# A change to a kernel

A Trainium2 kernel in raw Bass. Each change is traced through the code before it is run; then its result is given, and at the end why.

## The inputs

From the reference program:

~~~python
D_MODEL = 1024
BATCH = 1
SEQ = 1024
DEPTH = 1
DEC_BATCH = 8
DEC_SEQ = 1
PAST_LEN = 4096
PAGE_SIZE = 128
HEAD_DIM = 64
D_ATTN = D_MODEL // 2
N_HEADS = D_ATTN // HEAD_DIM
D_CONV = D_MODEL - D_ATTN
CONV_WIDTH = 3
WIN_KEYS = 128
DILATIONS = (1, 4, 16)
MAX_WINDOW = WIN_KEYS * max(DILATIONS)
N_GROUPS = 4
EXPERTS_PER_GROUP = 8
N_EXPERTS = N_GROUPS * EXPERTS_PER_GROUP
TOP_K = 2
D_EXPERT = D_MODEL // 2
MOE_BLOCK = 128
EPS = 1e-6
NEG = -1e30
kernel_name = 'hymba_dilated_shortconv_hmoe_step'
_drawn_inputs = setup_inputs
def setup_inputs(seed: int = 0) -> dict:
    key = jax.random.key(seed)
    ks = jax.random.split(key, 20)
    w_buf = min(MAX_WINDOW, PAST_LEN)
    def nrm(k, shape, scale):
        return jax.random.normal(k, shape, jnp.float32) * scale
    def gain(k, shape):
        return 1.0 + 0.01 * jax.random.normal(k, shape, jnp.float32)
    return {
        'x_prompt': nrm(ks[0], (BATCH, SEQ, D_MODEL), 1.0),
        'x_sample': nrm(ks[1], (DEC_BATCH, DEC_SEQ, D_MODEL), 1.0),
        'cache_k': nrm(ks[2], (DEPTH, DEC_BATCH, w_buf, N_HEADS, HEAD_DIM), 1.0),
        'cache_v': nrm(ks[3], (DEPTH, DEC_BATCH, w_buf, N_HEADS, HEAD_DIM), 1.0),
        'state_conv': nrm(ks[4], (DEPTH, DEC_BATCH, CONV_WIDTH - 1, D_CONV), 1.0),
        'norm_mix': gain(ks[5], (DEPTH, D_MODEL)),
        'w_in': nrm(ks[6], (DEPTH, D_MODEL, 3 * D_ATTN + 3 * D_CONV), D_MODEL ** -0.5),
        'conv_w': nrm(ks[7], (DEPTH, CONV_WIDTH, D_CONV), CONV_WIDTH ** -0.5),
        'norm_out_attn': gain(ks[8], (DEPTH, D_ATTN)),
        'norm_out_conv': gain(ks[9], (DEPTH, D_CONV)),
        'w_out': nrm(ks[10], (DEPTH, D_MODEL, D_MODEL), D_MODEL ** -0.5),
        'norm_ffn': gain(ks[11], (DEPTH, D_MODEL)),
        'w_router_group': nrm(ks[12], (DEPTH, D_MODEL, N_GROUPS), D_MODEL ** -0.5),
        'b_router_group': nrm(ks[13], (DEPTH, N_GROUPS), 0.01),
        'w_router_expert': nrm(ks[14], (DEPTH, D_MODEL, N_EXPERTS), D_MODEL ** -0.5),
        'b_router_expert': nrm(ks[15], (DEPTH, N_EXPERTS), 0.01),
        'w_gate': nrm(ks[16], (DEPTH, N_EXPERTS, D_MODEL, D_EXPERT), D_MODEL ** -0.5),
        'w_up': nrm(ks[17], (DEPTH, N_EXPERTS, D_MODEL, D_EXPERT), D_MODEL ** -0.5),
        'w_down': nrm(ks[18], (DEPTH, N_EXPERTS, D_EXPERT, D_MODEL), D_EXPERT ** -0.5),
        'norm_final': gain(ks[19], (D_MODEL,)),
    }
def setup_inputs(seed=0):
    import zlib
    import numpy as np
    out = dict(_drawn_inputs(seed))
    spreads = {}
    factors = {'norm_mix': 2.959,
     'norm_out_attn': 4.3,
     'norm_out_conv': 4.614,
     'norm_ffn': 3.223,
     'b_router_group': 8.0,
     'b_router_expert': 4.92,
     'norm_final': 5.648}
    for name, (base, spread) in spreads.items():
        noise = np.random.default_rng([zlib.crc32(name.encode()), seed]).standard_normal(out[name].shape)
        drawn = base * np.exp(spread * noise) if base else spread * noise
        out[name] = __import__('jax').numpy.asarray(drawn.astype(out[name].dtype))
    for name, factor in factors.items():
        out[name] = (out[name] * factor).astype(out[name].dtype)
    return out
~~~

## The kernel

This version passes the check below. Parts that the changes do not touch are left out, as marked.

~~~python
from contextlib import ExitStack
import numpy as np
import concourse.bass as bass
from concourse import mybir
F32 = mybir.dt.float32
F32R = mybir.dt.float32r
I32 = mybir.dt.int32
ALU = mybir.AluOpType
ACT = mybir.ActivationFunctionType
X = mybir.AxisListType.X
P = 128
D = 1024
KD = D // P
SEQ = 1024
NS = 8
NTOK = SEQ + NS
NT = SEQ // P + 1
NQ = SEQ // P
H = 8
DH = 64
DA = H * DH
MA = DA // P
# ... lines 23 to 37 left out
NEG = -1e30
# ... lines 39 to 41 left out
def constants():
# ... lines 43 to 49 left out
    dist = p + (SEQ - P) - np.arange(SEQ)[None, :]
    count = sum(((dist >= 0) & (dist % d == 0) & (dist <= d * WIN)).astype(np.int32) for d in DIL)
    amask = np.where(count > 0, np.log(np.maximum(count, 1)), NEG).astype(np.float32)
    smask = np.full((NS, NS, H), NEG, np.float32)
    smask[np.arange(NS), np.arange(NS)] = np.log(len(DIL))
    return const, amask, smask.reshape(NS, NS * H)
# ... lines 56 to 58 left out
def program(nc, a):
    with ExitStack() as ctx:
        def sb(name, shape, dt=F32):
            return ctx.enter_context(nc.sbuf_tensor(name, shape, dt))
        def sem(name):
            return ctx.enter_context(nc.semaphore(name))
        base = -(-nc.sbuf_base // 32) * 32
        def at(name, offset, shape, dt=F32):
            return nc.alloc_sbuf_tensor_at(name, [P] + list(shape), dt, offset=base + offset)[:]
        class Pack:
            def __init__(self, start, end):
                self.next, self.end = start, end
            def __call__(self, name, shape, dt=F32):
                t = at(name, self.next, shape, dt)
# ... lines 73 to 77 left out
        QT, CT, MISC, WOUT = 145408, 161920, 178432, 79872
        keep = Pack(0, XRES)
        cst = keep("cst", [4 * P + 2 * NT + 1])
        gout = keep("gout", [KD])
        cw = keep("cw", [MA, CONV])
        cstate = keep("cstate", [MA, 2, NS])
        uout = keep("uout", [MA, NS + 2])
        SROW = keep.next
        srow = keep("srow", [3, DA])[0:NS]
        stat = keep("stat", [96])
# ... lines 88 to 90 left out
        oexp = keep("oexp", [OVER + 1], I32)
        gi_s = keep("gi_s", [1], I32)[0:SLOTS]
        si_s = keep("si_s", [1], I32)[0:SLOTS]
        ident, ramp = cst[:, 0:P], cst[:, P:2 * P]
        before, ones = cst[:, 2 * P:3 * P], cst[:, 3 * P:4 * P]
        tokv = cst[:, 4 * P:4 * P + NT]
# ... lines 97 to 104 stand in the diff
        NXT, NXN = 4, 3
        pack = Pack(XRES, WEI)
        xt = [pack(f"x_tile{s}", [D]) for s in range(NXT)]
        xn = [pack(f"xn{s}", [D]) for s in range(NXN)]
        gmix = pack("gmix", [D])
        junk = pack("junk", [D])
        pack = Pack(XRES, WEI)
        kT = pack("kT", [MA, NTOK])
        v = pack("v", [NQ, DA])
        pack = Pack(WEI, QT)
        h_hi = pack("h_hi", [KD, NTOK], F32R)
        h_lo = pack("h_lo", [KD, NTOK], F32R)
        w_raw = [pack(f"w_raw{s}", [KD, P]) for s in range(3)]
        w_hi = [pack(f"w_hi{s}", [KD, P], F32R) for s in range(2)]
        w_lo = [pack(f"w_lo{s}", [KD, P], F32R) for s in range(2)]
        own = pack("own", [DA])[0:NS]
        own_sum = pack("own_sum", [H])[0:NS]
        qT = at("qT", QT, [MA, NTOK])
        cT = at("cT", CT, [MA, NTOK])
        kn = at("kn", CT, [NQ, DA])
        pack = Pack(MISC, END)
# ... lines 126 to 128 left out
        z = pack("z", [NTOK])
        vT = [pack("vT0", [NTOK]), at("vT1", cc_at, [NTOK])]
        kv = pack("kv", [2, len(DIL) * DA])
        sscore = pack("sscore", [len(DIL) + 1, NS * H])
        sprob = pack("sprob", [3 * P + NS])[0:64]
# ... lines 134 to 143 stand in the diff
        xres = at("xres", XRES, [NT, D])
        pack = Pack(WEI + 16384, WOUT)
        a_hi = [pack(f"a_hi{s}", [2 * MA, P], F32R) for s in range(2)]
        a_lo = [pack(f"a_lo{s}", [2 * MA, P], F32R) for s in range(2)]
        pack = Pack(MISC, END)
        sq = [pack(f"sq{s}", [2 * MA, P]) for s in range(2)]
        sqs = [pack(f"sq_sum{s}", [2, P]) for s in range(2)]
        h2 = [pack(f"h2_{s}", [D]) for s in range(2)]
        h2T = [pack(f"h2T{s}", [KD, P]) for s in range(2)]
        gffn = pack("gffn", [D])
        wr = pack("wr", [KD, NGRP + NE])
        rbias = pack("rbias", [NGRP + NE])
        lg = pack("lg", [NT, NGRP + NE])
        rt = Pack(MISC, TMP)
# ... lines 158 to 162 left out
        r_le, r_eq8, r_oh, r_le2 = (rt(f"rl{i}", [NT, EPG]) for i in range(4))
# ... lines 164 to 176 left out
        wg = [at(f"w_gate{s}", unit(u), [KD, DE]) for s, u in enumerate((0, 3))]
        wu = [at(f"w_up{s}", unit(u), [KD, DE]) for s, u in enumerate((1, 5))]
        wd = [at(f"w_down{s}", unit(u), [DE // P, D]) for s, u in enumerate((4, 6))]
        wg_lo = [at(f"w_gate_lo{s}", unit(u), [KD, DE], F32R) for s, u in enumerate((0, 3))]
        wu_lo = [at(f"w_up_lo{s}", unit(u), [KD, DE], F32R) for s, u in enumerate((1, 5))]
        wd_lo = [at(f"w_down_lo{s}", unit(u), [DE // P, D], F32R) for s, u in enumerate((4, 6))]
        wg_hi = at("w_gate_hi", unit(2), [KD, DE], F32R)
        wu_hi = at("w_up_hi", unit(7), [KD, DE], F32R)
        wd_hi = at("w_down_hi", unit(8), [DE // P, D], F32R)
        pack = Pack(TMP, END)
        xg = pack("x_rows", [D])[0:SLOTS]
        xT_hi = pack("xT_hi", [KD, SLOTS], F32R)
        xT_lo = pack("xT_lo", [KD, SLOTS], F32R)
        sg = pack("silu_gate", [DE])[0:SLOTS]
        ysb = pack("y_rows", [D])[0:SLOTS]
        pack = Pack(SROW, SROW + 12 * DA)
# ... lines 193 to 196 left out
        pack = Pack(WEI, QT)
        yt = [pack(f"y_tile{s}", [2, D]) for s in range(NY)]
        ot = [pack(f"out_tile{s}", [D]) for s in range(NO)]
        gfin = pack("gfin", [D])
        fjunk = pack("fjunk", [D])
        psum = ctx.enter_context(nc.psum_tensor("psum", [P, 8 * 512], F32))
        def bank(b, n=1):
            return psum[:, 512 * b:512 * (b + n)]
        h2_d = nc.dram_tensor("h2_rows", [NTOK, D], F32, kind="Internal").ap()
        y_d = nc.dram_tensor("y_rows", [2 * NTOK, D], F32, kind="Internal").ap()
# ... lines 207 to 239 left out
        spv_ready = sem("spv_ready")
        s_attn = sem("s_attn")
        s_ready = sem("s_ready")
        masked = sem("masked")
        exped = sem("exped")
# ... lines 245 to 254 stand in the diff
        a_ready = sem("a_ready")
        sq_ready = sem("sq_ready")
        sq_summed = sem("sq_summed")
        ssq_ready = sem("ssq_ready")
        std_ac_ready = sem("std_ac_ready")
# ... lines 260 to 279 left out
        class Flow:
            def __init__(self, tag):
                self.gate_in = [[sem(f"{tag}_gate_in{s}_{h}") for h in range(2)] for s in range(2)]
                self.up_in = [[sem(f"{tag}_up_in{s}_{h}") for h in range(2)] for s in range(2)]
                self.down_in = [[sem(f"{tag}_down_in{s}_{h}") for h in range(2)] for s in range(2)]
# ... lines 285 to 314 left out
        tiles = [("q", m) for m in range(MA)] + [("k", m) for m in range(MA)] + [("v", m) for m in range(MA)]
        for m in range(MA):
            tiles += [("c", m), ("u", m), ("b", m)]
        column = {"q": 0, "k": DA, "v": 2 * DA, "b": 3 * DA, "c": 3 * DA + 512, "u": 3 * DA + 1024}
# ... lines 319 to 322 left out
        for kind, m in tiles[1:]:
# ... lines 324 to 331 left out
            if (kind, m) == ("v", MA - 1):
                groups += [("kn", i, 0) for i in range(NQ)] + [("vn", MA - 1, j) for j in range(3)]
        number = {g: i for i, g in enumerate(groups)}
        taker = []
        taken = {"act": 0, "dve": 0}
        for i, g in enumerate(groups):
            e = "dve" if g[0] in "ubx" or (g[0] == "q" and i % 2) else "act"
            taken[e] += 1
            taker.append((e, taken[e]))
        def wait_emptied(eng, g):
            e, n = taker[g]
            eng.wait_ge(act_emptied if e == "act" else dve_emptied, n)
        def group_psum(g):
            return bank(g % 4)
        SCORE_AT = 5
        TURN_AT = SCORE_AT + NS
        VALUES_AT = len(tiles) - 6
# ... lines 349 to 364 stand in the diff
            def load_win(t):
                kind, m = tiles[t]
                c = column[kind] + m * P
                if t >= 3:
                    sp.wait_ge(w_ready, t - 2)
                sp.dma_start(w_raw[t % 3], a["w_in"][:, c:c + P].rearrange("(k p) n -> p k n", p=P)
                             ).then_inc(win_in[t % 3], 16)
            def load_x(t):
                if t >= NXT:
                    sp.wait_ge(xn_ready, t - NXT + 1)
                src = a["x_prompt"][t * P:(t + 1) * P, :] if t < NQ else a["x_sample"]
# ... lines 376 to 389 left out
            for t in range(3, len(tiles)):
                load_win(t)
                if tiles[t] == ("b", 1):
                    for m in range(MA):
# ... lines 394 to 397 left out
                    for i in range(NQ):
# ... lines 399 to 404 left out
            sp.dma_start(amask, a["amask"]).then_inc(mask_in, 16)
            sp.wait_ge(u_ready, MA)
# ... lines 407 to 410 left out
            for k in range(KD):
# ... lines 412 to 414 left out
            sp.dma_start(gffn, a["norm_ffn"].partition_broadcast(P)).then_inc(router_in, 16)
            sp.dma_start(wr, a["w_router"]).then_inc(router_in, 16)
            sp.dma_start(rbias, a["b_router"].partition_broadcast(P)).then_inc(router_in, 16)
            sp.wait_ge(v_out, 16)
            sp.wait_ge(pv_done, NSTEP)
# ... lines 420 to 426 stand in the diff
                for h in range(2):
                    sp.dma_start(half_of(wg[s], h), a["w_gate"][e * P:(e + 1) * P, h * HALF:(h + 1) * HALF]
                                 ).then_inc(f.gate_in[s][h], 16)
            def load_up(f, s, e):
                for h in range(2):
# ... lines 432 to 495 left out
        def _(pe):
            mm = nc.tensor.matmul
            pe.wait_ge(const_in, 16)
            def proj(g):
# ... lines 500 to 502 left out
                ps = group_psum(g)
# ... lines 504 to 541 left out
            def query_all_partitions(b):
# ... lines 543 to 546 left out
                mm(bank(4 + b % 2), ident[0:NS, b:b + 1].broadcast_to([NS, P]), srow[:, 0, :],
                   start=True, stop=True).then_inc(qb_ready, 1)
            def sample_scores_turned():
                pe.wait_ge(scored, NS + 1)
                ps = bank(6)[0:64, :]
                for r in range(3):
                    nc.tensor.transpose(ps[:, r * P:(r + 1) * P], sscore[:, r, :], ident)
                nc.tensor.transpose(ps[:, 3 * P:3 * P + NS], sscore[0:NS, 3, :], ident[0:NS, 0:NS]
                                    ).then_inc(sT_ready, 1)
            def sample_probs_turned():
                pe.wait_ge(sp_ready, 1)
                ps = bank(7)
                for r in range(3):
                    nc.tensor.transpose(ps[:, r * 64:(r + 1) * 64], sprob[:, r * P:(r + 1) * P], ident[0:64, 0:64])
                nc.tensor.transpose(ps[0:NS, 192:256], sprob[:, 3 * P:3 * P + NS], ident[0:64, 0:64]
                                    ).then_inc(spT_ready, 1)
            def sample_values(b):
                out = bank(4).rearrange("p (m c) -> p m c", m=8)
                if b == 0:
                    pe.wait_ge(spT_copied, 1)
                    for m in range(MA):
                        mm(out[:, m, :], srow[:, 2, m * P:(m + 1) * P], sprobT[0:NS, 3, :],
                           start=(m == 0), stop=False, skip_group_check=True)
                n = NS + b
                pe.wait_ge(kv_in[n % 2], 48 * (n // 2 + 1))
                for r in range(3):
                    for m in range(MA):
                        ins = mm(out[:, m, b * H:(b + 1) * H], kv[:, n % 2, r * DA + m * P:r * DA + (m + 1) * P],
                                 sprobT[:, r, b * H:(b + 1) * H], start=False, stop=(r == 2),
                                 skip_group_check=True)
# ... lines 577 to 580 left out
            for g, (kind, i, n) in enumerate(groups):
# ... lines 582 to 585 left out
                if SCORE_AT <= t < SCORE_AT + NS:
                    query_all_partitions(t - SCORE_AT)
                if t == TURN_AT:
                    sample_scores_turned()
                if t == TURN_AT + 4:
                    sample_probs_turned()
# ... lines 592 to 654 stand in the diff
                    pe.wait_ge(wo_ready, KD)
                pe.wait_ge(sq_summed, t + 1)
                if t:
                    pe.wait_ge(std_ac_ready, t)
                for c in range(2):
                    ins = mm(bank(6)[0:w, 2 * t + c:2 * t + c + 1], sqs[t % 2][:, c, 0:w], ones[:, 0:1],
# ... lines 661 to 663 left out
                for half in range(2):
                    for c in range(2):
                        g = 4 * t + 2 * half + c
                        if g >= 4:
                            pe.wait_ge(o_used, g - 3)
                        out = bank(2 * half + c)[0:w, :]
                        cols = slice(half * 512, (half + 1) * 512)
                        for m in range(c * MA, (c + 1) * MA):
                            first_m, last_m = m == c * MA, m == (c + 1) * MA - 1
                            hi, lo = a_hi[t % 2][:, m, :], a_lo[t % 2][:, m, :]
                            if w < P:
                                out = bank(2 * half + c)
                            mm(out, hi, wo_hi[:, m, cols], start=first_m, stop=False)
                            mm(out, lo, wo_hi[:, m, cols], start=False, stop=False)
                            ins = mm(out, hi, wo_lo[:, m, cols], start=False, stop=last_m)
                        ins.then_inc(o_ready, 1)
            def route(t):
# ... lines 681 to 684 left out
                for half in range(2):
                    if t >= 1:
                        pe.wait_ge(h2T_copied, 2 * t)
                    for c in range(4):
                        k = 4 * half + c
                        ins = nc.tensor.transpose(bank(4 + half)[:, c * w:(c + 1) * w],
                                                  h2[t % 2][0:w, k * P:(k + 1) * P], ident[0:w, 0:w])
# ... lines 692 to 696 left out
                for k in range(KD):
                    ins = mm(bank(7)[0:w, t * NR:(t + 1) * NR], h2T[t % 2][:, k, 0:w], wr[:, k, :],
                             start=(k == 0), stop=(k == KD - 1))
# ... lines 700 to 786 left out
        def unload_group(eng, copy, g):
            kind, i, n = groups[g]
            ps = group_psum(g)
# ... lines 790 to 803 left out
        def _(act):
            steps = [0]
            def step(ins):
                steps[0] += 1
                ins.then_inc(act_step, 1)
                act.wait_ge(act_step, steps[0])
            def square_sum(t):
                w = rows(t)
                act.wait_ge(x_in[t], 16)
                step(nc.scalar.activation(junk[0:w, :], xt[t % NXT][0:w, :], ACT.Square, accum_out=ssq_x[0:w, t:t + 1]))
                nc.scalar.activation(std_x[0:w, t:t + 1], ssq_x[0:w, t:t + 1], ACT.Sqrt, bias=eps[0:w, :],
                                     scale=1.0 / D).then_inc(std_ready, 1)
            def upper_weights(t):
# ... lines 817 to 820 left out
                nc.scalar.copy(w_hi[t % 2], w_raw[t % 3]).then_inc(w_hi_ready, 1)
# ... lines 822 to 825 left out
            for g, (kind, i, n) in enumerate(groups):
                if n == 0 and (kind, i) in tiles and tiles.index((kind, i)) + 1 < len(tiles):
                    upper_weights(tiles.index((kind, i)) + 1)
                if kind == "x":
                    w = rows(i)
                    act.wait_ge(group_done, g + 1)
                    nc.scalar.copy(h_hi[:, 4 * n:4 * n + 4, i * P:i * P + w],
# ... lines 833 to 836 left out
                if taker[g][0] == "act":
                    act.wait_ge(group_done, g + 1)
                    if kind == "q":
                        ins = nc.scalar.mul(qT[:, i, n * TC:(n + 1) * TC], group_psum(g)[:, 0:TC], DH ** -0.5)
                    elif kind == "c":
                        if i >= 1:
                            wait_emptied(act, number["u", i - 1, n])
                        else:
                            act.wait_ge(group_done, number["vn", MA - 1, 2] + 1)
                        ins = nc.scalar.copy(cc[:, n * TC:(n + 1) * TC], group_psum(g)[:, 0:TC])
                    else:
                        if kind == "v" and i >= 2:
                            act.wait_ge(group_done, number["vn", i - 2, 2] + 1)
                        ins = unload_group(act, nc.scalar.copy, g)
# ... lines 851 to 853 left out
                if tiles.index((kind, i)) == TURN_AT + 2:
                    act.wait_ge(smax_ready, 1)
                    nc.scalar.activation(sprob, bank(6)[0:64, 0:3 * P + NS], ACT.Exp, bias=sneg,
                                         accum_out=sl).then_inc(sexp_ready, 1)
                if tiles.index((kind, i)) == TURN_AT + 4:
                    act.wait_ge(spT_ready, 1)
                    nc.scalar.copy(sprobT[0:NS, 3, :], bank(7)[0:NS, 192:256])
# ... lines 861 to 904 stand in the diff
                cols = slice(t * P, t * P + w)
                nc.scalar.activation(sq[t % 2][:, 0:MA, 0:w], qT[:, :, cols], ACT.Square)
                nc.scalar.activation(sq[t % 2][:, MA:2 * MA, 0:w], cT[:, :, cols], ACT.Square).then_inc(sq_ready, 1)
                nc.scalar.copy(a_hi[t % 2][:, 0:MA, 0:w], qT[:, :, cols])
                nc.scalar.copy(a_hi[t % 2][:, MA:2 * MA, 0:w], cT[:, :, cols]).then_inc(a_hi_ready, 1)
            def roots(t):
# ... lines 911 to 914 left out
                nc.scalar.activation(std_ac[0:w, :], bank(6)[0:w, 2 * t:2 * t + 2], ACT.Sqrt, bias=eps[0:w, :],
                                     scale=1.0 / DA).then_inc(std_ac_ready, 1)
            def root_ffn(t):
# ... lines 918 to 923 left out
                step(nc.scalar.activation(h2[c][0:w, :], xres[0:w, t, :], ACT.Square, accum_out=ssq_f[0:w, c:c + 1]))
                nc.scalar.activation(std_f[0:w, c:c + 1], ssq_f[0:w, c:c + 1], ACT.Sqrt, bias=eps[0:w, :],
                                     scale=1.0 / D).then_inc(std_f_ready, 1)
            def copy_h2T(t):
                w = rows(t)
                for half in range(2):
                    act.wait_ge(h2T_ready, 2 * t + half + 1)
                    if t >= 2:
                        act.wait_ge(lg_ready, t - 1)
                    nc.scalar.copy(h2T[t % 2][:, 4 * half:4 * half + 4, 0:w],
                                   bank(4 + half)[:, 0:4 * w].rearrange("p (k t) -> p k t", k=4)
# ... lines 935 to 945 left out
            nc.scalar.activation(r_d, r_d, ACT.Exp).then_inc(gexp_ready, 1)
            act.wait_ge(vd_ready, 1)
            nc.scalar.activation(r_vd, r_vd, ACT.Exp).then_inc(vexp_ready, 1)
            def upper_rows(f, n):
                for half in range(2):
                    act.wait_ge(f.xT_ready, 2 * n + (half + 1))
                    nc.scalar.copy(xT_hi[:, 4 * half:4 * half + 4, :],
                                   bank(4 + half)[:, 0:4 * SLOTS].rearrange("p (k t) -> p k t", k=4)
                                   ).then_inc(f.xT_hi_done, 1)
            def upper_weight(dst, src, chunks, ready, landed, count):
                half = chunks // 2
                for c in range(2):
                    part = slice(c * half, (c + 1) * half)
                    act.wait_ge(landed[c], count)
                    nc.scalar.copy(dst[:, part, :], src[:, part, :]).then_inc(ready, 1)
# ... lines 961 to 969 left out
            def copy_y(f, n):
                act.wait_ge(f.y_done, n + 1)
                nc.scalar.copy(ysb, bank(2, 2)[0:SLOTS, :]).then_inc(f.y_out, 1)
# ... lines 973 to 1019 left out
            for t in range(NT):
# ... lines 1021 to 1026 left out
                nc.scalar.activation(std_f[0:w, c:c + 1], ssq_f[0:w, c:c + 1], ACT.Sqrt, bias=eps[0:w, :],
                                     scale=1.0 / D).then_inc(fin_std, 1)
        @block.vector
        def _(dve):
            vec = nc.vector
            steps = [0]
            def step(ins):
                steps[0] += 1
                ins.then_inc(dve_step, 1)
                dve.wait_ge(dve_step, steps[0])
            def normalise(t):
# ... lines 1038 to 1042 left out
                vec.scalar_tensor_tensor(out=xn[t % NXN][0:w, :], in0=xt[t % NXT][0:w, :], scalar=rst_x[0:w, t:t + 1],
                                         in1=gmix[0:w, :], op0=ALU.mult, op1=ALU.mult).then_inc(xn_ready, 1)
# ... lines 1045 to 1058 left out
            def own_scores():
# ... lines 1060 to 1062 left out
                vec.tensor_tensor(sscore[0:NS, 3, :].rearrange("p (b h) -> p b h", b=NS),
                                  ssm.rearrange("p (b h) -> p b h", b=NS),
                                  own_sum.unsqueeze(1).broadcast_to([NS, NS, H]), ALU.add).then_inc(scored, 1)
            def conv(m):
# ... lines 1067 to 1076 left out
                vec.tensor_copy(uout[:, m, :], u[:, SEQ:NTOK + 2]).then_inc(u_ready, 1)
# ... lines 1078 to 1082 left out
            for g, (kind, i, n) in enumerate(groups):
                if n == 0 and (kind, i) in tiles and tiles.index((kind, i)) + 1 < len(tiles):
                    lower_weights(tiles.index((kind, i)) + 1)
                if taker[g][0] == "dve":
                    dve.wait_ge(group_done, g + 1)
                    ps = group_psum(g)
                    if kind == "x":
# ... lines 1090 to 1092 left out
                        ins = vec.tensor_tensor(h_lo[:, 4 * n:4 * n + 4, there],
                                                ps[:, 0:4 * w].rearrange("p (k t) -> p k t", k=4),
                                                h_hi[:, 4 * n:4 * n + 4, there].bitcast(F32), ALU.subtract)
                    elif kind == "q":
                        ins = vec.tensor_scalar(qT[:, i, n * TC:(n + 1) * TC], ps[:, 0:TC], DH ** -0.5, None, ALU.mult)
                    elif kind == "u":
# ... lines 1099 to 1101 left out
                        ins = vec.tensor_tensor(u[:, 2 + n * TC:2 + (n + 1) * TC], ps[:, 0:TC],
                                                cc[:, n * TC:(n + 1) * TC], ALU.mult)
                    elif kind == "b":
                        if i == 0 and n == 0:
                            dve.wait_ge(kn_out, 16)
                        ins = vec.tensor_tensor(cT[:, i, n * TC:(n + 1) * TC], ps[:, 0:TC],
                                                z[:, n * TC:(n + 1) * TC], ALU.mult)
# ... lines 1109 to 1127 left out
                if t == TURN_AT + 1:
                    dve.wait_ge(sT_ready, 1)
                    step(vec.tensor_reduce(smx, bank(6)[0:64, 0:3 * P + NS], X, ALU.max))
                    vec.tensor_scalar(sneg, smx, -1.0, None, ALU.mult).then_inc(smax_ready, 1)
                if t == TURN_AT + 3:
                    dve.wait_ge(sexp_ready, 1)
                    step(vec.reciprocal(srl, sl))
                    vec.tensor_scalar(sprob, sprob, srl, None, ALU.mult).then_inc(sp_ready, 1)
            dve.wait_ge(spv_ready, 1)
            out = bank(4).rearrange("p (m b h) -> p m b h", m=8, b=NS)
            for m in range(MA):
                for e in range(2):
                    part = slice(e * DH, (e + 1) * DH)
# ... lines 1141 to 1187 stand in the diff
                w = rows(t)
                dve.wait_ge(sq_ready, t + 1)
                if t >= 2:
                    dve.wait_ge(ssq_ready, t - 1)
                vec.tensor_reduce(sqs[t % 2][:, :, 0:w],
                                  sq[t % 2][:, :, 0:w].rearrange("p (c m) t -> p c t m", c=2), X, ALU.add
                                  ).then_inc(sq_summed, 1)
                dve.wait_ge(a_hi_ready, t + 1)
                for c, src in enumerate((qT, cT)):
                    m = slice(c * MA, (c + 1) * MA)
# ... lines 1198 to 1200 left out
            def residual(t):
# ... lines 1202 to 1204 left out
                step(vec.reciprocal(rst_ac[0:w, :], std_ac[0:w, :]))
                for half in range(2):
                    x = xres[0:w, t, half * 512:(half + 1) * 512]
                    for c in range(2):
                        dve.wait_ge(o_ready, 4 * t + 2 * half + c + 1)
                        ins = vec.scalar_tensor_tensor(out=x, in0=bank(2 * half + c)[0:w, :], scalar=rst_ac[0:w, c:c + 1],
                                                       in1=x, op0=ALU.mult, op1=ALU.add)
                        ins.then_inc(o_used, 1)
                        dve.wait_ge(o_used, 4 * t + 2 * half + c + 1)
            def router_rows(t):
# ... lines 1215 to 1217 left out
                step(vec.reciprocal(rst_f[0:w, c:c + 1], std_f[0:w, c:c + 1]))
                vec.scalar_tensor_tensor(out=h2[c][0:w, :], in0=xres[0:w, t, :], scalar=rst_f[0:w, c:c + 1],
                                         in1=gffn[0:w, :], op0=ALU.mult, op1=ALU.mult).then_inc(h2_ready, 1)
# ... lines 1221 to 1223 left out
            for t in range(NT):
# ... lines 1225 to 1228 left out
                if t >= 1:
                    w = rows(t - 1)
                    dve.wait_ge(lg_ready, t)
                    vec.tensor_tensor(lg[0:w, t - 1, :], bank(7)[0:w, (t - 1) * NR:t * NR], rbias[0:w, :], ALU.add
# ... lines 1233 to 1340 left out
            def lower_rows(f, n):
                for half in range(2):
                    dve.wait_ge(f.xT_hi_done, 2 * n + (half + 1))
# ... lines 1344 to 1346 left out
            def lower_weight(dst, src, hi, chunks, ready, n, split):
                half = chunks // 2
                for c in range(2):
                    part = slice(c * half, (c + 1) * half)
# ... lines 1351 to 1359 left out
            def hidden(f, n):
                dve.wait_ge(f.silu_done, n + 1)
                dve.wait_ge(f.up_done, n + 1)
                vec.tensor_tensor(hid, bank(1)[0:SLOTS, :], sg, ALU.mult).then_inc(f.hid_done, 1)
# ... lines 1364 to 1410 left out
            def finish(t):
# ... lines 1412 to 1417 left out
                vec.scalar_tensor_tensor(out=ot[t % NO][0:w, :], in0=xres[0:w, t, :], scalar=rst_f[0:w, c:c + 1],
                                         in1=gfin[0:w, :], op0=ALU.mult, op1=ALU.mult).then_inc(fin_out, 1)
# ... lines 1420 to 1426 left out
        def _(pool):
# ... lines 1428 to 1437 left out
            pool.wait_ge(x_in[NQ], 16)
            for n in range(2 * NS):
# ... lines 1440 to 1444 left out
                for r, d in enumerate(DIL):
                    keys = src[b, WBUF - d * WIN:WBUF, :].rearrange("(j d) c -> j d c", d=d)[:, 0, :]
                    gp.dma_start(kv[:, n % 2, r * DA:(r + 1) * DA], keys).then_inc(kv_in[n % 2], 16)
# ... lines 1448 to 1469 left out
            gp.memset(stat[0:1, 95:96], 0.0).then_inc(all_sent, 1)
# ... lines 1471 to 1474 left out
def kernel(**inputs):
# ... lines 1476 to 1478 left out
    const, amask, smask = constants()
# ... lines 1480 to 1511 left out
~~~

## The check

Each version is built for the chip and then run in the instruction-level simulator with its race detector on. The run must end, and the outputs must be finite and agree with the reference within bounds. A version can fail by a data race, a semaphore race, a deadlock, NaN or inf, wrong values, a read of memory that it has not written, or a refusal by the build. The simulator fills memory that was never written with NaN and refuses most reads of bytes that still belong to an earlier tile.

## Change 1, to the kernel above

~~~diff
--- before.py
+++ after.py
@@ -97,8 +97,9 @@
         destv = cst[:, 4 * P + NT:4 * P + 2 * NT]
         eps = cst[:, 4 * P + 2 * NT:4 * P + 2 * NT + 1]
         ssq_x, std_x, rst_x = stat[:, 0:9], stat[:, 9:18], stat[:, 18:27]
-        mx_n, neg_n = stat[:, 27:30], stat[:, 30:33]
-        lsum, rl = stat[:, 33:65], stat[:, 80:82]
+        neg_n = stat[:, 27:31].rearrange("p (s h) -> p s h", s=2)
+        lsum = stat[:, 33:41].rearrange("p (s h) -> p s h", s=4)
+        rl = stat[:, 41:45].rearrange("p (s h) -> p s h", s=2)
         smx, sneg, sl, srl = stat[0:64, 65:66], stat[0:64, 66:67], stat[0:64, 67:68], stat[0:64, 68:69]
         std_ac, rst_ac = stat[:, 70:72], stat[:, 72:74]
         ssq_f, std_f, rst_f = stat[:, 74:76], stat[:, 76:78], stat[:, 78:80]
@@ -134,10 +135,10 @@
         sprobT = pack("sprobT", [len(DIL) + 1, NS * H])
         ssm = pack("ssm", [NS * H])[0:NS]
         pack = Pack(WEI, WOUT)
-        sm = [pack(f"scores{s}", [D]) for s in range(3)]
-        pt = [pack(f"probsT{s}", [D]) for s in range(2)]
+        sm = [pack(f"scores{s}", [2, SEQ]) for s in range(2)]
+        pt = [pack("probsT0", [2 * SEQ]), at("probsT1", MISC + 16384, [2 * SEQ])]
         amask = pack("amask", [SEQ])
-        an = [pack(f"attn{s}", [DA]) for s in range(4)]
+        weight = [pack(f"row_weight{s}", [P]) for s in range(2)]
         wo_raw = [at(f"wo_raw{s}", MISC + 4096 * s, [D]) for s in range(4)]
         wo_hi = at("wo_hi", WOUT, [KD, D], F32R)
         wo_lo = at("wo_lo", WOUT + 32768, [KD, D], F32R)
@@ -245,10 +246,10 @@
         pT_ready = sem("pT_ready")
         pT_act = sem("pT_act")
         pT_dve = sem("pT_dve")
+        rl_ready = sem("rl_ready")
+        weight_ready = sem("weight_ready")
         pv_done = sem("pv_done")
-        an_ready = sem("an_ready")
-        aT_ready = sem("aT_ready")
-        aT_copied = sem("aT_copied")
+        attended = sem("attended")
         wo_hi_ready = sem("wo_hi_ready")
         wo_ready = sem("wo_ready")
         a_hi_ready = sem("a_hi_ready")
@@ -349,16 +350,28 @@
         def values_after(t):
             n = t - VALUES_AT
             return [] if n < 0 else [0, 1] if n == 0 else [NS - 2, NS - 1] if n == 5 else [n + 1]
-        steps_of = [(b, h) for b in range(NQ) for h in range(H)]
+        steps_of = [(i, m) for i in reversed(range(NQ)) for m in range(MA)]
         NSTEP = len(steps_of)
-        PAIR = 2 * H
-        def sum_column(n):
-            i, h = steps_of[n]
-            return H * (2 * (n // PAIR % 2) + (i % 2)) + h
-        def turned(k):
-            return k, 2 * (k // 2 % 2) + k % 2
-        turn_step = {H * (k + 1) + 5: k for k in range(NQ)}
-        split_step = {36 + 3 * k: k for k in range(KD)}
+        units = []
+        first_unit = []
+        copier = []
+        copied = {"act": 0, "dve": 0}
+        for step_n, (tile, _) in enumerate(steps_of):
+            first_unit.append(len(units))
+            for part, lo in enumerate(range(0, 2 * (tile + 1), 4)):
+                e = "dve" if part % 2 else "act"
+                copied[e] += 1
+                copier.append((e, copied[e]))
+                units.append((step_n, lo, min(2 * (tile + 1), lo + 4)))
+        first_unit.append(len(units))
+        def wait_copied(eng, g):
+            e, n = copier[g]
+            eng.wait_ge(pT_act if e == "act" else pT_dve, n)
+        def units_of(n, e):
+            return [g for g in range(first_unit[n], first_unit[n + 1]) if copier[g][0] == e]
+        def unit_psum(g):
+            return bank(4 + g % 3)
+        split_step = {9 + 3 * k: k for k in range(KD)}
         block = ctx.enter_context(nc.Block())
         @block.sync
         def _(sp):
@@ -420,7 +433,6 @@
             for t in range(NT):
                 src = a["x_prompt"][t * P:(t + 1) * P, :] if t < NQ else a["x_sample"]
                 sp.dma_start(xres[0:rows(t), t, :], src).then_inc(xres_in[t], 16)
-            sp.wait_ge(aT_ready, NQ)
             def half_of(t, h):
                 return t.rearrange("p k n -> p (k n)")[:, h * HALF:(h + 1) * HALF]
             def load_gate(f, s, e):
@@ -592,63 +604,61 @@
                 for b in values_after(t):
                     sample_values(b)
             def scores(n):
-                i, h = steps_of[n]
-                m, lo = h // 2, DH * (h % 2)
-                if n >= 2:
-                    pe.wait_ge(masked, n - 1)
-                ps = bank(2 * (n % 2), 2)
+                i, m = steps_of[n]
+                if n >= 1:
+                    pe.wait_ge(masked, 2 * n)
                 width = (i + 1) * P
                 for at in range(0, width, 512):
                     w = min(512, width - at)
-                    ins = mm(ps[:, at:at + w], qT[lo:lo + DH, m, i * P:(i + 1) * P], kT[lo:lo + DH, m, at:at + w],
-                             start=True, stop=True)
-                ins.then_inc(s_ready, 1)
-            def pT_wait(n):
-                if n % 3 == 0:
-                    pe.wait_ge(pT_dve, n // 3 + 1)
-                else:
-                    pe.wait_ge(pT_act, n - n // 3)
+                    for h in range(2):
+                        head = slice(DH * h, DH * (h + 1))
+                        ins = mm(bank(2 * h, 2)[:, at:at + w], qT[head, m, i * P:(i + 1) * P], kT[head, m, at:at + w],
+                                 start=True, stop=True)
+                        if at + w == width:
+                            ins.then_inc(s_ready, 1)
             def turn_probs(n):
                 i = steps_of[n][0]
-                pe.wait_ge(exped, n + 1)
+                for g in range(first_unit[n], first_unit[n + 1]):
+                    lo, hi = units[g][1:]
+                    pe.wait_ge(exped, 2 * n + (2 if hi > i + 1 else 1))
+                    if g >= 3:
+                        wait_copied(pe, g - 3)
+                    for j in range(lo, hi):
+                        h, b = divmod(j, i + 1)
+                        ins = nc.tensor.transpose(unit_psum(g)[:, (j - lo) * P:(j - lo + 1) * P],
+                                                  sm[n % 2][:, h, b * P:(b + 1) * P], ident)
+                    ins.then_inc(pT_ready, 1)
+            def spread_sums(n):
+                pe.wait_ge(rl_ready, n + 1)
                 if n >= 1:
-                    pT_wait(n - 1)
-                ps = bank(4, 2)
+                    pe.wait_ge(attended, n)
+                for h in range(2):
+                    mm(bank(7)[DH * h:DH * (h + 1), P:2 * P], rl[:, n % 2, h:h + 1].broadcast_to([P, DH]), ident,
+                       start=True, stop=True, skip_group_check=True)
+            def weigh_values(n):
+                i, m = steps_of[n]
+                for e in ("act", "dve"):
+                    if units_of(n, e):
+                        wait_copied(pe, units_of(n, e)[-1])
                 for j in range(i + 1):
-                    ins = nc.tensor.transpose(ps[:, j * P:(j + 1) * P], sm[n % 3][:, j * P:(j + 1) * P], ident)
-                ins.then_inc(pT_ready, 1)
-            def weigh_values(n):
-                i, h = steps_of[n]
-                pT_wait(n)
-                if n >= 2:
-                    pe.wait_ge(an_ready, n - 1)
-                if n + 2 in turn_step:
-                    pe.wait_ge(aT_copied, turn_step[n + 2] + 1)
-                pair = slice(h // 2 * P, (h // 2 + 1) * P)
-                for j in range(i + 1):
-                    ins = mm(bank(6 + n % 2)[:, 0:P], pt[n % 2][:, j * P:(j + 1) * P], v[:, j, pair],
-                             start=(j == 0), stop=(j == i))
+                    for h in range(2):
+                        head = slice(DH * h, DH * (h + 1))
+                        k = h * (i + 1) + j
+                        ins = mm(bank(7)[head, 0:P], v[:, j, m * P + DH * h:m * P + DH * (h + 1)],
+                                 pt[n % 2][:, k * P:(k + 1) * P], start=(j == 0), stop=(j == i),
+                                 skip_group_check=True)
                 ins.then_inc(pv_done, 1)
-            def turn_attention(n, k):
-                a_slot = turned(k)[1]
-                pe.wait_ge(an_ready, min(n - 3, NSTEP))
-                if k and n - 4 >= NSTEP:
-                    pe.wait_ge(aT_copied, k)
-                for m in range(MA):
-                    ins = nc.tensor.transpose(bank(7)[:, m * P:(m + 1) * P], an[a_slot][:, m * P:(m + 1) * P], ident)
-                ins.then_inc(aT_ready, 1)
             for g in range(len(groups) - 4, len(groups)):
                 wait_emptied(pe, g)
             pe.wait_ge(s_attn, 1)
-            for n in range(NSTEP + 8):
+            for n in range(NSTEP + 3):
+                if 2 <= n < NSTEP + 2:
+                    turn_probs(n - 2)
                 if n < NSTEP:
                     scores(n)
-                if 3 <= n < NSTEP + 3:
+                if n >= 3:
+                    spread_sums(n - 3)
                     weigh_values(n - 3)
-                if 2 <= n < NSTEP + 2:
-                    turn_probs(n - 2)
-                if n in turn_step:
-                    turn_attention(n, turn_step[n])
             def project(t):
                 w = rows(t)
                 if t == 0:
@@ -861,44 +871,44 @@
                     nc.scalar.copy(sprobT[:, 0:3, :], bank(7)[:, 0:192].rearrange("p (r c) -> p r c", r=3)
                                    ).then_inc(spT_copied, 1)
             def copy_pT(n):
-                w = (steps_of[n][0] + 1) * P
-                act.wait_ge(pT_ready, n + 1)
                 if n >= 2:
                     act.wait_ge(pv_done, n - 1)
-                nc.scalar.copy(pt[n % 2][:, 0:w], bank(4, 2)[:, 0:w]).then_inc(pT_act, 1)
+                for g in units_of(n, "act"):
+                    lo, hi = units[g][1:]
+                    act.wait_ge(pT_ready, g + 1)
+                    nc.scalar.copy(pt[n % 2][:, lo * P:hi * P], unit_psum(g)[:, 0:(hi - lo) * P]).then_inc(pT_act, 1)
+            def copy_weight(n):
+                act.wait_ge(pv_done, n + 1)
+                if n >= 2:
+                    act.wait_ge(attended, n - 1)
+                nc.scalar.copy(weight[n % 2], bank(7)[:, P:2 * P]).then_inc(weight_ready, 1)
             def exponent(n):
-                i, h = steps_of[n]
-                w = (i + 1) * P
-                act.wait_ge(masked, n + 1)
-                if n >= 2 * PAIR:
-                    act.wait_ge(an_ready, n - 2 * PAIR + 1)
-                c = sum_column(n)
-                nc.scalar.activation(sm[n % 3][:, 0:w], sm[n % 3][:, 0:w], ACT.Exp, bias=neg_n[:, n % 3:n % 3 + 1],
-                                     accum_out=lsum[:, c:c + 1]).then_inc(exped, 1)
-            def copy_aT(k):
-                i = turned(k)[0]
-                act.wait_ge(aT_ready, k + 1)
-                nc.scalar.copy(qT[:, :, i * P:(i + 1) * P], bank(7).rearrange("p (m t) -> p m t", m=MA)
-                               ).then_inc(aT_copied, 1)
+                w = (steps_of[n][0] + 1) * P
+                if n >= 4:
+                    act.wait_ge(attended, n - 3)
+                for h in range(2):
+                    act.wait_ge(masked, 2 * n + h + 1)
+                    p = sm[n % 2][:, h, 0:w]
+                    nc.scalar.activation(p, p, ACT.Exp, bias=neg_n[:, n % 2, h:h + 1], scale=-1.0,
+                                         accum_out=lsum[:, n % 4, h:h + 1]).then_inc(exped, 1)
             def upper_wo(k):
                 act.wait_ge(wo_in[k % 4], 16 * (k // 4 + 1))
                 nc.scalar.activation(wo_hi[:, k, :], wo_raw[k % 4], ACT.Copy, scale=gout[:, k:k + 1]
                                      ).then_inc(wo_hi_ready, 1)
-            for n in range(NSTEP + 8):
-                if 2 <= n < NSTEP + 2 and (n - 2) % 3:
+            for n in range(NSTEP + 4):
+                if n >= 4:
+                    copy_weight(n - 4)
+                if 2 <= n < NSTEP + 2:
                     copy_pT(n - 2)
-                if n < NSTEP:
-                    exponent(n)
-                if n in turn_step:
-                    copy_aT(turn_step[n])
+                if 1 <= n < NSTEP + 1:
+                    exponent(n - 1)
                 if n in split_step:
                     upper_wo(split_step[n])
             def squares(t):
                 w = rows(t)
                 if t == 0:
                     act.wait_ge(wo_ready, KD)
-                    act.wait_ge(pT_ready, NSTEP)
-                    act.wait_ge(pv_done, NSTEP)
+                    act.wait_ge(attended, NSTEP)
                 if t >= 2:
                     act.wait_ge(o_ready, 4 * (t - 1))
                     act.wait_ge(sq_summed, t - 1)
@@ -1141,47 +1151,44 @@
                     ins = vec.tensor_copy(qT[part, m, SEQ:NTOK], out[part, m, :, 2 * m + e])
             ins.then_inc(s_attn, 1)
             def mask(n):
-                i = steps_of[n][0]
-                w = (i + 1) * P
+                w = (steps_of[n][0] + 1) * P
                 if n == 0:
                     dve.wait_ge(mask_in, 16)
-                dve.wait_ge(s_ready, n + 1)
-                if n >= 3:
-                    dve.wait_ge(pT_ready, n - 2)
-                c = n % 3
-                step(vec.tensor_tensor_reduce(sm[c][:, 0:w], bank(2 * (n % 2), 2)[:, 0:w], amask[:, SEQ - w:SEQ],
-                                              1.0, NEG, ALU.add, ALU.max, mx_n[:, c:c + 1]))
-                vec.tensor_scalar(neg_n[:, c:c + 1], mx_n[:, c:c + 1], -1.0, None, ALU.mult).then_inc(masked, 1)
+                if n >= 2:
+                    dve.wait_ge(pT_ready, first_unit[n - 1])
+                for h in range(2):
+                    dve.wait_ge(s_ready, 2 * n + h + 1)
+                    vec.tensor_tensor_reduce(sm[n % 2][:, h, 0:w], bank(2 * h, 2)[:, 0:w], amask[:, SEQ - w:SEQ],
+                                             -1.0, -NEG, ALU.add, ALU.min, neg_n[:, n % 2, h:h + 1]).then_inc(masked, 1)
             def copy_pT(n):
-                w = (steps_of[n][0] + 1) * P
-                dve.wait_ge(pT_ready, n + 1)
                 if n >= 2:
                     dve.wait_ge(pv_done, n - 1)
-                vec.tensor_copy(pt[n % 2][:, 0:w], bank(4, 2)[:, 0:w]).then_inc(pT_dve, 1)
+                for g in units_of(n, "dve"):
+                    lo, hi = units[g][1:]
+                    dve.wait_ge(pT_ready, g + 1)
+                    vec.tensor_copy(pt[n % 2][:, lo * P:hi * P], unit_psum(g)[:, 0:(hi - lo) * P]).then_inc(pT_dve, 1)
+            def invert_sums(n):
+                dve.wait_ge(exped, 2 * n + 2)
+                vec.reciprocal(rl[:, n % 2, :], lsum[:, n % 4, :]).then_inc(rl_ready, 1)
             def divide(n):
-                i, h = steps_of[n]
-                c = sum_column(n)
-                r = rl[:, n % 2:n % 2 + 1]
-                dve.wait_ge(exped, n + 1)
-                step(vec.reciprocal(r, lsum[:, c:c + 1]))
+                i, m = steps_of[n]
                 dve.wait_ge(pv_done, n + 1)
-                if n >= 2 * PAIR and n % PAIR == 0:
-                    dve.wait_ge(aT_ready, 2 * (n // PAIR - 1))
-                half = h % 2 * DH
-                vec.tensor_scalar(an[c // H][:, h * DH:(h + 1) * DH], bank(6 + n % 2)[:, half:half + DH],
-                                  r, None, ALU.mult).then_inc(an_ready, 1)
+                dve.wait_ge(weight_ready, n + 1)
+                vec.tensor_tensor(qT[:, m, i * P:(i + 1) * P], bank(7)[:, 0:P], weight[n % 2], ALU.mult
+                                  ).then_inc(attended, 1)
             def lower_wo(k):
                 dve.wait_ge(wo_hi_ready, k + 1)
                 vec.scalar_tensor_tensor(out=wo_lo[:, k, :], in0=wo_raw[k % 4], scalar=gout[:, k:k + 1],
                                          in1=wo_hi[:, k, :].bitcast(F32), op0=ALU.mult, op1=ALU.subtract
                                          ).then_inc(wo_ready, 1)
-            for n in range(NSTEP + 8):
+            for n in range(NSTEP + 4):
+                if n >= 4:
+                    divide(n - 4)
+                if 2 <= n < NSTEP + 2:
+                    invert_sums(n - 2)
+                    copy_pT(n - 2)
                 if n < NSTEP:
                     mask(n)
-                if 3 <= n < NSTEP + 3:
-                    divide(n - 3)
-                if 2 <= n < NSTEP + 2 and (n - 2) % 3 == 0:
-                    copy_pT(n - 2)
                 if n in split_step:
                     lower_wo(split_step[n])
             def lower_attention(t):
~~~

### Trace

1. Hunks in order.
- `stat` slices: `neg_n` 27:31, `lsum` 33:41, `rl` 41:45. `mx_n` goes.
- Buffers: `sm` is two slots of [2, SEQ], `pt[1]` moves to MISC+16384, `weight` is new, `an` goes.
- Semaphores: `rl_ready`, `weight_ready` and `attended` replace `an_ready`, `aT_ready` and `aT_copied`.
- Schedule: 32 steps (tile, head pair) in reversed tile order, `units` of up to four blocks, `split_step` 9+3k.
- Sync: the wait on `aT_ready` goes.
- PE: head-pair scores in banks 0-3, units in banks 4-6, values and spread sums in bank 7.
- ACT: `copy_pT` per unit, `copy_weight`, negated `exponent`; `squares` waits on `attended`.
- DVE: fused `mask`, `invert_sums`, and `divide` straight into `qT`.

2. Space. From WEI: `sm` takes 2 x 8192 = 16384, `pt[0]` reaches 24576, `amask` 28672, `weight` 29696. The old layout took 32768, so it shrinks. `pt[1]` ends at MISC+24576. The later MISC pack puts `sq` at 0..8192, `sqs` to 10240, `h2` to 18432, `h2T` to 26624, and `gffn` from 26624. The early `gffn`, `wr` and `rbias` DMAs therefore start above `pt[1]`, and `wo_raw` ends at 16384, just below it.

3. Does `pt[1]` hit live projection data? It lies over parts of the MISC pack, which holds `z`, `vT0` and `kv`; lines 126-128 are left out. The first `pt[1]` write follows PE transposes, which follow `pe.wait_ge(s_attn, 1)`. PE has by then passed every projection group and `sample_values`, whose reads waited on `kv_in`. DVE readers of `z` precede `s_attn`. This closes by those waits.

4. Slices. `neg_n` is [P,2,2] from 4 columns, `lsum` [P,4,2] from 8, `rl` [P,2,2] from 4. Columns 33:45 lie within what `lsum` held before, clear of `smx` at 65. Shapes fit.

5. Units. Tile 7 has 16 blocks, giving units (0,4), (4,8), (8,12), (12,16) by act, dve, act, dve. Tile 2 has 6 blocks, giving (0,4) act and (4,6) dve. Tile 0 gives only (0,2) act. `first_unit` is 0, 4, 8, ... and has a closing entry. `copied` counts follow each engine's issue order, so `wait_copied` thresholds are exact. Tiles 1 and 0 have no dve unit, and `if units_of(n, e)` skips them.

6. Scores. For n=0, i=7, PE writes head 0 in banks 0,1 and head 1 in banks 2,3, and increments `s_ready` at each head's last chunk: 1, then 2. `mask(0)` waits for 1 and 2. For n=1, `masked` >= 2 says both reads are finished. Row tiles 0 and 64 run side by side, which is a hazard only in one bank; here their banks differ.

7. Mask arithmetic. The reduce has scale -1.0 and min from 1e30. The same call before passed 1.0, NEG, add, max. With the scale on the sum, `sm` = -(s+mask) and `neg_n` = -max. Exp with scale -1.0 and that bias gives exp(s+mask-max), and masked keys give 0. The Trainium skill does not say where this call applies its scale; on the product-after-op reading the result is right. If the scale touched in0 alone, the mask sign would be wrong. That is a residual risk. The mask slice gives dist = p+128i-k, unchanged.

8. Is `sm[n%2]` reused too early? `mask(n)` waits `pT_ready >= first_unit[n - 1]`; for n=2 that is 4, all units of step 0. Those followed `exped` 2, so ACT's reads of `neg_n` and its in-place writes are ordered too. Removing `step` is sound because no DVE instruction now reads the reduce's output.

9. Transposes. At tile 7, unit 1 has hi=8, not above 8, so it needs only head 0 (`exped` 2n+1); unit 2 needs 2n+2. At tile 2, unit 0 covers 0..4 with hi=4>3 and waits for both. Bank 4+g%3 is rewritten after `wait_copied(pe, g - 3)`. The blocks land at k = h(i+1)+b, which is what `weigh_values` reads.

10. Bank 7. `spread_sums` computes rl[q] on each of 64 rows from a broadcast stationary operand and `ident`, into columns 128:256. Then values go into columns 0:128, partitions 0:64 and 64:128. A start flag clears bits over the bank in the written quadrants; the heads own disjoint quadrants, and the spread results are finished data that need no bits. Interleaved heads thus accumulate safely. Column tiles may share a bank on disjoint partitions.

11. Bank 7 collisions. ACT `copy_weight` waits `pv_done` n+1, DVE `divide` waits `weight_ready` n+1, and PE's next spread waits `attended` n+1 counted for that step. The three engines take turns. `divide` has one PSUM input and one SBUF input, which is legal.

12. Slot reuse. `rl[n%2]`: `invert_sums(n)` follows `divide(n-2)`, whose `pv_done` wait puts it after the spread of n-2. `lsum[n%4]`: exponent(4) waits `attended` 1, after inversion 0. `weight[n%2]`: copy n waits `attended` n-1, that is step n-2. `pt`: both copiers wait `pv_done` n-1. All cover the last reader.

13. Output place. `divide` overwrites `qT[:, m, tile i]`, read only by scores(n), which finished before `pv_done` n+1. Head 2m sits on partitions 0:64 and 2m+1 on 64:128, as `qT` was filled after the old transpose.

14. Deadlock. Take iteration d=10. PE turns 8: exped 18 comes from ACT iteration 9, whose mask was DVE iteration 8. Unit 3 needs unit 0 copied by ACT iteration 10, which first needs `pv_done` 7 for copy_weight(6), from PE iteration 9. PE 9's spread(6) needs `rl_ready` 7 from DVE iteration 8 and `attended` 6 from DVE iteration 9, which needs copy_weight(5) in ACT iteration 9. ACT 9 ends with exponent(8), needing `attended` 5, from DVE iteration 8. DVE 10 then runs divide(6), invert 8, copies 8 and mask 10; scores(10) needs `masked` 20, from DVE 9. No cycle appears. Last trips: PE reaches 34 (step 31), ACT and DVE 35, so divide(31) gives `attended` 32. `split_step` ends at 30, in range.

15. Sync's lost wait. `pv_done` 32 is behind every PE read of `kT`, `v`, `sm` and `pt`, as PE matmuls complete in order. The gate load's `unit` base is left out. The `a_hi` pack from WEI+16384 leaves exactly the `sm` area below it, dead by then. The only later readers are `weight` and bank 7, and `weight` lies where `a_lo` goes.

16. Projection. `squares` waits `attended` 32, so `a_hi`, `a_lo` and `sq` overwrite dead bytes. PE in banks 0-3 and 6 follows `sq_summed` and the copies. `upper_wo` at trip 9 comes after `pT_ready`, past all `h_hi` use.

17. Weighing. No fault was found. The riskiest access is bank 7 shared by three engines, closed by `pe.wait_ge(attended, n)`. What remains is the scale meaning in the reduce and the left-out placement of the expert weights. The forecast is a pass.

Verdict before the run: it passes the check (chance of passing: 85 in 100).

### Result

The version passed the check. It also gave the right result on a Trainium2 chip.

## Why change 1 passed

A near version failed with a data race:

~~~text
PsumBankConflict: PSUM bank conflict (core 0): Activation READ(psum) and the earlier PE WRITE(psum) both use PSUM bank 7, partitions 0-31, and nothing orders them: the earlier instruction is PE instruction #2053 and engine Activation is only synchronized with PE instructions through #2042.
Prior Instruction I-3040 :  PE Matmult out=[dt.float32@psum_set+3584:[[4096, 64], [1, 128]]] in=[dt.float32@probsT0_99_set+640:[[2048, 128], [1, 128]], dt.float32@v_72_set+2560:[[4096, 128], [1, 64]]] start_tensor_calc=False stop_tensor_calc=False tile_size=(128, 64) tile_position=(0, 0) 
[cut]
~~~

From that version to this one:

~~~diff
--- before.py
+++ after.py
@@ -248,5 +248,4 @@
         pT_dve = sem("pT_dve")
         rl_ready = sem("rl_ready")
-        spread = sem("spread")
         weight_ready = sem("weight_ready")
         pv_done = sem("pv_done")
@@ -635,7 +634,6 @@
                     pe.wait_ge(attended, n)
                 for h in range(2):
-                    ins = mm(bank(7)[DH * h:DH * (h + 1), P:2 * P], rl[:, n % 2, h:h + 1].broadcast_to([P, DH]), ident,
-                             start=True, stop=True, skip_group_check=True)
-                ins.then_inc(spread, 1)
+                    mm(bank(7)[DH * h:DH * (h + 1), P:2 * P], rl[:, n % 2, h:h + 1].broadcast_to([P, DH]), ident,
+                       start=True, stop=True, skip_group_check=True)
             def weigh_values(n):
                 i, m = steps_of[n]
@@ -881,5 +879,5 @@
                     nc.scalar.copy(pt[n % 2][:, lo * P:hi * P], unit_psum(g)[:, 0:(hi - lo) * P]).then_inc(pT_act, 1)
             def copy_weight(n):
-                act.wait_ge(spread, n + 1)
+                act.wait_ge(pv_done, n + 1)
                 if n >= 2:
                     act.wait_ge(attended, n - 1)
~~~

The easiest place to break was bank 7, which three engines now share. PE writes `rl` spread over columns 128 to 255 and then accumulates the values in columns 0 to 127. ACT reads the first part in `copy_weight`, and DVE reads the second in `divide`.

The columns differ, but the PSUM page says any two engines on one bank and quadrant collide, whatever the address. `act.wait_ge(pv_done, n + 1)` therefore makes ACT wait for the last value matmul, not merely for the spread. `divide` waits for `weight_ready`, and the next `spread_sums` waits with `pe.wait_ge(attended, n)`, so the engines take turns.

The near version shows what that first wait prevents. There ACT waited on `spread`, which was incremented before `weigh_values` ran. The message names an Activation read against PE #2053, with ACT synchronised only through #2042. The write starts at `psum_set+3584`, which is 7 x 512, so column 0 of bank 7. Its operands `probsT0_99_set+640` and `v_72_set+2560` are block 5 of head 0, a value matmul of `weigh_values`. The ACT instruction is not printed, but it is likely the copy in `copy_weight`, the one ACT read of bank 7 whose wait differs.

The trace in hindsight. Step 11 decided it: `copy_weight` waits for `pv_done`, `divide` for `weight_ready`, and PE for `attended`. Step 17 named the bank but only PE's wait as closing it; the near version had that wait too and still failed, so the `pv_done` wait matters as much.

Step 14 is false in "ACT 9 ends with exponent(8)": 9 is in `split_step`, so `upper_wo(0)` follows. Its waits on `wo_in` add no cycle, and the run ended. Step 14 is also false in "Unit 3 needs unit 0": step 8 is tile 5, whose 12 blocks make only units 0 to 2, so in that trip `wait_copied(pe, g - 3)` reaches only units of step 7. The wait on a unit of the same step occurs for tiles 7 and 6, which have four units.

The pass supports the reduce scaling that step 7 left open, since masks of the wrong sign would give wrong values. Step 3 and step 15 rested partly on left-out lines, the MISC pack and `unit`; the result shows no clash there.

To carry over. When a change puts a second kind of result into a PSUM bank that PE is still filling, check that the reader waits for PE's earlier writes to that bank and quadrant, not just for the columns it reads, and that PE's later writes there wait for the reader.
